# A change to a kernel

A Trainium2 kernel in raw Bass. Each change is traced through the code before it is run; then its result is given, and at the end why.

## The inputs

From the reference program:

~~~python
D_MODEL = 2048
BATCH = 1
SEQ = 512
DEPTH = 1
CHUNK = 64
HEAD_DIM = 128
SWA_Q_HEADS = 8
SWA_KV_HEADS = 2
SWA_GROUP = SWA_Q_HEADS // SWA_KV_HEADS
WINDOW = 128
WINDOW_CHUNKS = WINDOW // CHUNK
FOX_HEADS = 8
Q_BLOCK = 128
ROPE_THETA = 10000.0
D_FF = ((8 * D_MODEL // 3 + 255) // 256) * 256
EPS = 1e-6
NEG_INF = -1e30
SWA_Q_W = SWA_Q_HEADS * HEAD_DIM
SWA_KV_W = SWA_KV_HEADS * HEAD_DIM
FOX_W = FOX_HEADS * HEAD_DIM
IN_WIDTHS = (SWA_Q_W, SWA_KV_W, SWA_KV_W, FOX_W, FOX_W, FOX_W, FOX_HEADS, D_MODEL, D_MODEL)
IN_TOTAL = sum(IN_WIDTHS)
kernel_name = 'hybrid_swa_sink_fox_swiglu_adaln_block'
_drawn_inputs = setup_inputs
def setup_inputs(seed: int = 0) -> dict:
    key = jax.random.key(seed)
    ks = jax.random.split(key, 20)
    L, D = DEPTH, D_MODEL
    def nrm(k, shape, scale):
        return jax.random.normal(k, shape, jnp.float32) * scale
    return {
        'x': nrm(ks[0], (BATCH, SEQ, D), 1.0),
        'c': nrm(ks[1], (BATCH, D), 1.0),
        'w_ada': nrm(ks[2], (L, D, 6 * D), 0.5 * D ** -0.5),
        'b_ada': nrm(ks[3], (L, 6 * D), 0.01),
        'norm1_w': 1.0 + nrm(ks[4], (L, D), 0.02),
        'w_in': nrm(ks[5], (L, D, IN_TOTAL), D ** -0.5),
        'b_forget': 1.0 + nrm(ks[6], (L, FOX_HEADS), 0.5),
        'swa_q_norm_w': 1.0 + nrm(ks[7], (L, HEAD_DIM), 0.02),
        'swa_k_norm_w': 1.0 + nrm(ks[8], (L, HEAD_DIM), 0.02),
        'swa_sinks': nrm(ks[9], (L, SWA_Q_HEADS), 0.5),
        'fox_q_norm_w': 1.0 + nrm(ks[10], (L, HEAD_DIM), 0.02),
        'fox_k_norm_w': 1.0 + nrm(ks[11], (L, HEAD_DIM), 0.02),
        'w_o_swa': nrm(ks[12], (L, SWA_Q_W, D), SWA_Q_W ** -0.5),
        'w_o_fox': nrm(ks[13], (L, FOX_W, D), FOX_W ** -0.5),
        'w_out': nrm(ks[14], (L, D, D), D ** -0.5),
        'norm2_w': 1.0 + nrm(ks[15], (L, D), 0.02),
        'w_ffn_in': nrm(ks[16], (L, D, 2 * D_FF), D ** -0.5),
        'w_ffn_out': nrm(ks[17], (L, D_FF, D), D_FF ** -0.5),
    }
def setup_inputs(seed=0):
    import zlib
    import numpy as np
    out = dict(_drawn_inputs(seed))
    spreads = {}
    factors = {'b_ada': 5.848,
     'norm1_w': 8.0,
     'swa_q_norm_w': 8.0,
     'swa_k_norm_w': 8.0,
     'swa_sinks': 8.0,
     'fox_q_norm_w': 8.0,
     'fox_k_norm_w': 8.0,
     'norm2_w': 8.0}
    for name, (base, spread) in spreads.items():
        noise = np.random.default_rng([zlib.crc32(name.encode()), seed]).standard_normal(out[name].shape)
        drawn = base * np.exp(spread * noise) if base else spread * noise
        out[name] = __import__('jax').numpy.asarray(drawn.astype(out[name].dtype))
    for name, factor in factors.items():
        out[name] = (out[name] * factor).astype(out[name].dtype)
    return out
~~~

## The kernel

This version passes the check below. Parts that the changes do not touch are left out, as marked.

~~~python
from contextlib import ExitStack
import numpy as np
import concourse.bass as bass
from concourse import mybir
P = 128
ALU = mybir.AluOpType
ACT = mybir.ActivationFunctionType
F32 = mybir.dt.float32
F32R = mybir.dt.float32r
D = 2048
S = 512
TB = S // P
KD = D // P
DH = 128
HQ = 8
KVH = 2
GROUP = HQ // KVH
# ... lines 18 to 31 left out
UK = 4
UN = 2 * P
RING = 4
# ... lines 35 to 42 left out
A_R, A_N, A_I = F_R, 8, HQ
B_R, B_N, B_I = A_R + A_N * A_I, 8, HQ
B_LAST = 4
C_R, C_N, C_I = B_R + B_N * (B_I - 1) + B_LAST, 4, D // UN
D_R, D_N, D_I = C_R + C_N * C_I, 8, D // UN // 2
E_R = D_R + D_N * D_I
STEP = KD // UK
ADA0_STEPS = 2 * D // UN
ADA_A, ADA_C = ADA0_STEPS, ADA0_STEPS + 2 * A_I
# ... lines 52 to 58 stand in the diff
CW = BLOCKS * HB
PAIRS = KD // 2
FG = DFF // HB
CHUNKS = (6, 8, 8)
PG = 2
# ... lines 64 to 81 left out
GROUPS = [(c, n, sum(CHUNKS[:c]), CHUNKS[c] // 2) for c in range(len(CHUNKS)) for n in range(OG)]
NG = len(GROUPS)
# ... lines 84 to 111 left out
def build_block(nc, x, c, w_ada, b_ada, norm1_w, w_in, b_forget, swa_q_norm_w, swa_k_norm_w,
                swa_sinks, fox_q_norm_w, fox_k_norm_w, w_o_swa, w_o_fox, w_out, norm2_w,
                w_ffn_in, w_ffn_out, consts, out):
    with ExitStack() as ctx:
        def sem(name):
            return ctx.enter_context(nc.semaphore(name))
        T = 4 * S
        arena_base = (nc.sbuf_base + 31) // 32 * 32
        arena_bytes = nc.sbuf_usable_end - arena_base
        def at(name, offset, cols, dt=F32):
            assert offset + 4 * cols <= arena_bytes, (name, offset, cols)
            return nc.alloc_sbuf_tensor_at(name, [P, cols], dt, offset=arena_base + offset)
        H = 0
        STORE = H + 2 * KD * T
        RAW = STORE + 36 * T
# ... lines 127 to 131 left out
        TAB = FORGET + 2 * T
# ... lines 133 to 147 left out
        rot = at("rot", STORE, 10 * S)
# ... lines 149 to 152 left out
        qf = at("qf", STORE + 20 * T, 8 * S)
        kf = at("kf", STORE + 28 * T, 8 * S)
# ... lines 155 to 220 left out
        fl_hi = at("fl_hi", W4 + 3 * T + 4 * KD * HQ, KD * HQ, F32R)
        fl_lo = at("fl_lo", W4 + 3 * T + 8 * KD * HQ, KD * HQ, F32R)
        BW = TAB + T + 8 * P
        logits = at("logits", BW, 10 * P)
# ... lines 225 to 231 stand in the diff
        fz = at("fz", FORGET, 2 * S)
        banks_2 = [ctx.enter_context(nc.psum_tensor(f"banks{b}", [P, 2 * S], F32)) for b in range(4)]
        bank = [banks_2[b // 2][:, b % 2 * S:(b % 2 + 1) * S] for b in range(8)]
        x_fm = nc.dram_tensor("x_fm", [KD, P, S], F32).ap()
# ... lines 236 to 240 left out
        raw_landed = [sem(f"raw_landed{s}") for s in range(RING)]
        hi_done, lo_done, unit_done = sem("hi_done"), sem("lo_done"), sem("unit_done")
        ada_mac, ada_summed, ada_cols = sem("ada_mac"), sem("ada_summed"), sem("ada_cols")
# ... lines 244 to 261 left out
        f_act, f_dve = sem("f_act"), sem("f_dve")
        y_posts, y_stats, y_chain = sem("y_posts"), sem("y_stats"), sem("y_chain")
        y_squared, y_sq_low, x_sq_done, x_sq_low = sem("y_squared"), sem("y_sq_low"), sem("x_sq_done"), sem("x_sq_low")
        x_posts, x_stats, x_chain = sem("x_posts"), sem("x_stats"), sem("x_chain")
# ... lines 266 to 272 stand in the diff
            sem("p_scaled"), sem("p_turned"), sem("pt_act"), sem("pt_dve"), sem("v_copied"),
            sem("pv_done"), sem("o_hi_done"), sem("o_ready"))
        gate_spilled, gates_landed = sem("gate_spilled"), sem("gates_landed")
        m_step, m_hi_done, m_ready = sem("m_step"), sem("m_hi_done"), sem("m_ready")
        xr_landed = [sem("xr_landed0"), sem("xr_landed1")]
        x2_done, x2_squared, x2_summed = sem("x2_done"), sem("x2_squared"), sem("x2_summed")
        r2_sum, r2_root, r2_ready, h2_scaled = sem("r2_sum"), sem("r2_root"), sem("r2_ready"), sem("h2_scaled")
        r2_kept = sem("r2_kept")
        y_spilled = sem("y_spilled")
        e_raw = [sem(f"e_raw{n}") for n in range(RING)]
# ... lines 283 to 293 left out
        w_in_k = w_in[0].rearrange("(t p) n -> p t n", p=P)
# ... lines 295 to 302 left out
        def tile(t, n, width=S):
            if isinstance(n, int):
                return t[:, n * width:(n + 1) * width]
            return t[:, bass.ds(n * width, width)]
        def col(t, n, k=1):
            return t[:, n:n + k] if isinstance(n, int) else t[:, bass.ds(n, k)]
        def unit(t, u):
            return t[:, (u % RING) * UK * UN:(u % RING + 1) * UK * UN]
        ph_a = dict(r=A_R, n=A_N, it=A_I, u=A_U, ada=ADA_A)
        ph_b = dict(r=B_R, n=B_N, it=B_I, u=B_U, ada=None)
        ph_c = dict(r=C_R, n=C_N, it=C_I, u=C_U, ada=ADA_C)
        ph_d = dict(r=D_R, n=D_N, it=D_I, u=D_U, ada=ADA_D)
        after = {id(a): b for a, b in zip((ph_a, ph_b, ph_c), (ph_b, ph_c, ph_d))}
        def ahead(ph, i, j, last):
            j += LEAD
            n = B_LAST if last and ph is ph_b else ph["n"]
            if j < n:
                return ph, i, j
            if not last:
                return ph, i + 1, j - n
            if ph is ph_d:
# ... lines 324 to 332 stand in the diff
            return tile((rot_r, val_r)[t], i + KVH)
        def sum_squares(dst, hi, low):
            nc.tensor.matmul(dst, lhsT=ones_r[:], rhs=hi, start=True, stop=False)
            return nc.tensor.matmul(dst, lhsT=ones_r[:], rhs=low, start=False, stop=True)
        def each(eng, n, body, start=0):
            if n - start > 1:
                with eng.Fori(start, n - 1) as i:
                    body(i, False)
            body(n - 1, True)
        def y_rotate(eng, y):
# ... lines 343 to 345 left out
            eng.wait_ge(y_chain, n + 1)
            eng.tensor_tensor(hd, tile(rot, y), hd, ALU.mult).then_inc(y_chain, 1)
            eng.wait_ge(y_chain, n + 2)
            eng.tensor_tensor(tmp[0:half], hd[half:DH], sin[half:DH, :], ALU.mult).then_inc(y_chain, 1)
            eng.tensor_tensor(tmp[half:DH], hd[0:half], sin[0:half, :], ALU.mult).then_inc(y_chain, 1)
            eng.wait_ge(y_chain, n + 4)
            eng.tensor_tensor(hd, hd, cos[:], ALU.mult).then_inc(y_chain, 1)
            eng.wait_ge(y_chain, n + 5)
            dst = tile(rot, y) if isinstance(y, int) else rot[:, bass.ds((y - 1) * S + S, S)]
            eng.tensor_tensor(dst, hd, tmp, ALU.add).then_inc(y_chain, 1)
# ... lines 356 to 391 left out
        Y_COLS = {Y11: 0, Y22: 1, Y12: 1, Y21: 0}
# ... lines 393 to 395 left out
        def both(banks):
            return banks_2[banks[0] // 2][:]
        def piece(s, q):
            return mov[:, s * 2 * CW + q * 2 * HB:s * 2 * CW + (q + 1) * 2 * HB]
# ... lines 400 to 408 stand in the diff
        def formed(i, what, d):
            n = 3 * (NV - V0) + 4 * S_BASE[i]
            steps = GROUPS[i][3]
            if what == "t":
# ... lines 413 to 456 left out
        swa_blocks = [list(range(max(qb - 1, 0), qb + 1)) for qb in range(TB)]
# ... lines 458 to 476 left out
        def _(sp):
            sp.dma_start(ident[:], consts[:, 0:P]).then_inc(const_landed, 16)
            def load_x(tb):
                sp.dma_start(x_rows[:, tb * D:(tb + 1) * D], x_tb[tb]).then_inc(x_landed[tb], 16)
            def load(u, src, width=UN):
                dst = unit(w_raw, u).rearrange("p (k n) -> p k n", k=UK)
                sp.dma_start(dst[:, :, 0:width], src).then_inc(raw_landed[u % RING], 32)
            def load_pair(u, kq, col0, col1):
                dst = unit(w_raw, u).rearrange("p (k n) -> p k n", k=UK)
                for t, c0 in enumerate((col0, col1)):
                    sp.dma_start(dst[:, :, t * P:(t + 1) * P],
                                 w_in_k[:, kq * UK:(kq + 1) * UK, bass.ds(c0, P)]).then_inc(raw_landed[u % RING], 16)
            def load_ada(u, kq, c0):
                load(u, w_ada_k[:, kq * UK:(kq + 1) * UK, bass.ds(c0, UN)])
            def split(r):
                sp.wait_ge(lo_done, r + 1)
            def summed(a):
                sp.wait_ge(ada_mac, UK * (a + 1))
            def load_first(p):
                k0 = p * GK
                dst = g_raw[p % 2][:].rearrange("p (k n) -> p k n", k=GK)
                for c0, a, b in ((KA0, 0, 4 * P), (G0 + D + (B_I - 1) * UN, 4 * P, GW)):
                    sp.dma_start(dst[:, :, a:b], w_in_k[:, k0:k0 + GK, c0:c0 + b - a]).then_inc(g_landed[p % 2], 16)
# ... lines 500 to 505 left out
            sp.wait_ge(vec_zeroed, 1)
            for v, r0 in ((c, 0), (norm1_w, KD), (norm2_w, 2 * KD)):
                sp.dma_start(vecrows[r0:r0 + KD, 0:P], v.rearrange("a (r p) -> (a r) p", p=P)).then_inc(vec_landed, 16)
# ... lines 509 to 513 left out
            for n in range(STEP * len(RG)):
                if n >= R_SLOTS:
                    sp.wait_ge(ada_mac, macs_to(n - R_SLOTS))
                load_chunk(n)
                if n in first_behind:
                    p = first_behind[n]
                    if p == 1:
                        sp.wait_ge(xn_ready, KD)
                    if p >= 2:
                        split(p - 2)
                    load_first(p)
            sp.wait_ge(ada_mac, macs_to(STEP * len(RG) - 2))
            with sp.Fori(0, A_I) as i:
                for j in range(A_N):
                    split(A_R + A_N * i + j - 2)
                    if j < 4:
                        load_pair(A_U + 2 * j, j, (i + QF0 // P) * P, (i + KF0 // P) * P)
                    else:
# ... lines 532 to 557 stand in the diff
                    load(D_U + 2 * j, w_out_k[:, (j % 4) * UK:(j % 4 + 1) * UK, bass.ds((j // 4) * UN + i * 2 * UN, UN)])
                    summed(STEP * ADA_D + D_N * i + j - 2)
                    load_ada(D_U + 2 * j + 1, j % STEP, (2 * ADA_D + j // STEP * 2) * P + i * 2 * UN)
            summed(STEP * (ADA_D + 2 * D_I) - 1)
            split(E_R - 1)
            for v, (part, g, s, steps) in enumerate(UNITS):
                if v >= RING:
                    sp.wait_ge(lo_p, v - RING + 1)
                    if v - RING >= V0:
                        sp.wait_ge(sums_done, 3 * (v - RING - V0 + 1))
                dst = e_raw_slot(v).rearrange("p (k n) -> p k n", k=2)
                for half, c0 in enumerate((DFF + g * HB, g * HB)):
                    sp.dma_start(dst[:, :, half * HB:(half + 1) * HB],
                                 w_fi_k[:, 2 * s:2 * s + 2, c0:c0 + HB]).then_inc(e_raw[v % RING], 16)
            def load_w(i, d, k, n, dst, got):
                c, g, p0, steps = GROUPS[i]
                t0, c0 = 2 * (p0 + 2 * d) + k, (2 * g + n) * S
                sp.dma_start(two(dst), w_fo_k[:, t0:t0 + 3:2, c0:c0 + S]).then_inc(got, 16)
            def load_b21(i):
                for d in range(GROUPS[i][3]):
                    sp.wait_ge(lo_p, NV + step_no(i, 3, d) + 1)
                    load_w(i, d, 1, 0, zw[d], x_landed[d])
            for d in range(GROUPS[0][3]):
                sp.wait_ge(lo_p, NV - RING + d + 1)
                sp.wait_ge(sums_done, 3 * (NV - RING + d - V0 + 1))
                load_w(0, d, 0, 0, xw[d], e_raw[d])
            sp.wait_ge(e_unit, NV - 1)
            for d in range(GROUPS[0][3]):
                load_w(0, d, 0, 1, yw[d], raw_landed[d])
            sp.wait_ge(e_unit, NV)
# ... lines 588 to 590 left out
            for i in range(1, NG):
                new = range(GROUPS[i - 1][3], GROUPS[i][3])
                if new:
                    sp.wait_ge(u_ready, FG)
                    sp.wait_ge(u_stored, 16 * FG)
                for d in range(GROUPS[i][3]):
                    if d not in new:
                        sp.wait_ge(lo_p, NV + step_no(i - 1, 4, d) + 1)
                    load_w(i, d, 0, 1, yw[d], raw_landed[d])
                for d in range(GROUPS[i][3]):
                    if d not in new:
                        sp.wait_ge(*formed(i - 1, "n", d))
                    load_w(i, d, 0, 0, xw[d], e_raw[d])
                for d in range(GROUPS[i][3]):
                    if d not in new:
                        sp.wait_ge(lo_p, NV + step_no(i - 1, 6, d) + 1)
                    load_w(i, d, 1, 1, zw[d], x_landed[d])
                load_b21(i)
            c0 = (GROUPS[NG - 1][1] * 2 + Y_COLS[Y21]) * S
            for t in range(2):
                sp.wait_ge(last_steps, 3 + t)
                sp.dma_start(out_tb[TOKENS[Y21] + t][:, c0:c0 + S], tile(y_at(NG - 1, Y21), t)).then_inc(out_stored, 16)
            sp.wait_ge(out_stored, 16 * 2)
            for slot, uses in enumerate((NG, NG, NG + OG - 1, NG - OG)):
                sp.wait_ge(y_stored[slot], 16 * uses)
        @block.tensor
        def _(pe):
# ... lines 618 to 717 left out
            def y_post(y, evicted):
# ... lines 719 to 729 left out
                mm.then_inc(y_posts, 1)
# ... lines 731 to 762 left out
            def weighted_values(blocks, n):
# ... lines 764 to 768 left out
                for kb, b0 in enumerate(starts(queries)):
                    n = len(queries[kb])
                    mm = nc.tensor.matmul(bank[4][:, kb * P:(kb + n) * P], lhsT=v_head[:, kb * P:(kb + 1) * P],
                                          rhs=pt[:, b0 * P:(b0 + n) * P], start=kb == 0, stop=kb == TB - 1,
                                          skip_group_check=True)
                mm.then_inc(pv_done, 1)
            for h in range(B_I):
                late = 1 if h == 0 else 0
                for j in range(B_N if h < B_I - 1 else B_LAST):
# ... lines 778 to 781 left out
                    halves = (range(0, 2), range(2, 4)) if h == 0 and j == 0 else (range(UK),)
                    for n, ks in enumerate(halves):
                        if n:
                            y_post(KVH + HQ - 1, 2 * HQ + 3)
# ... lines 786 to 800 stand in the diff
                    if j == 2 + late:
# ... lines 802 to 815 stand in the diff
                    if j == 6 + late:
                        weighted_values(swa_blocks, 2 * h + 2)
            pe.wait_ge(act_evicted, 34)
            for i in range(C_I):
                for j in range(C_N):
# ... lines 821 to 827 left out
                    gemm(C_R + C_N * i + j, C_R + j, hi, lo, UK * (j % 2),
# ... lines 829 to 835 left out
            for i in range(D_I):
                for j in range(D_N):
                    if j % 4 == 0:
                        pe.wait_ge(m_step, 6 * C_I + 2 + j // 2)
# ... lines 840 to 846 left out
            pe.wait_ge(col_copied, ADA_D + 2 * D_I + 1)
# ... lines 848 to 1023 left out
        def _(act):
            def split(ph, i, j, last):
                at_ = ahead(ph, i, j, last)
                if at_ is None:
                    return
                r, slot, use = numbers(*at_)
                act.wait_ge(raw_landed[slot], use * 32 + 32)
                act.wait_ge(unit_done, r - RING + 1)
                ws = numbers(at_[0], 0, at_[2])[0] % RING
                view = [unit(t, s) for t, s in ((w_raw, slot), (w_hi, ws))]
                nc.scalar.activation(view[1], view[0], ACT.Copy).then_inc(hi_done, 1)
# ... lines 1035 to 1073 left out
            def first_high(p):
# ... lines 1075 to 1077 left out
                nc.scalar.activation(first_hi(p)[:], g_raw[p % 2][:], ACT.Copy).then_inc(hi_done, 1)
            def h_tile(n, k, t, src, a, b, whole):
# ... lines 1080 to 1082 left out
                nc.scalar.activation(tile(h_hi, k), tile(whole, t), ACT.Copy).then_inc(h_hi_done, 1)
# ... lines 1084 to 1086 left out
            nc.scalar.activation(fl_hi[:], fl_raw[:], ACT.Copy).then_inc(fl_hi_done, 1)
# ... lines 1088 to 1117 left out
            def y_evict(y, b, done=None):
# ... lines 1119 to 1122 left out
                nc.scalar.activation(tile(sq, 1), bank[b + 1][:], ACT.Copy).then_inc(done or act_evicted, 1)
            def y_roots(y):
                act.wait_ge(y_posts, y + 1)
                nc.scalar.activation(tile(rs, 0), bank[6][:], ACT.Sqrt, bias=eps[:], scale=1.0 / DH).then_inc(y_rooted, 1)
                nc.scalar.activation(tile(val, y), bank[7][:], ACT.Copy).then_inc(y_stats, 1)
            def spill_x(i):
                for k in (i, i + KD // 2):
                    act.dma_start(x_fm[bass.ds(k, 1)].rearrange("k p s -> p (k s)"), tile(x_raw, k)).then_inc(x_spilled, 16)
# ... lines 1131 to 1141 left out
            for t in range(2):
                nc.scalar.activation(tile(rot, A_I + t), bank[2 + t][:], ACT.Sigmoid).then_inc(gate_out, 1)
# ... lines 1144 to 1147 left out
            act.wait_ge(ada_mac, UK * STEP * ADA0_STEPS)
            split(ph_a, 0, 1 - LEAD, False)
            act.wait_ge(gate_out, 2)
            act.dma_start(gate_fm[KD + 2 * (B_I - 1):KD + 2 * B_I].rearrange("k p s -> p k s"),
                          rot[:, A_I * S:(A_I + 2) * S].rearrange("p (k s) -> p k s", k=2)).then_inc(gate_early, 16)
# ... lines 1153 to 1159 left out
            nc.scalar.activation(fk_rows[:], fk_set[:], ACT.Copy).then_inc(f_dve, 1)
# ... lines 1161 to 1168 left out
            def heads(i, last):
                for j in range(A_N):
# ... lines 1171 to 1173 left out
                    if j == 1:
                        act.wait_ge(x_chain, 4 * i + 4)
                        act.wait_ge(y_chain, 6 * i + 6)
                        y_roots(i + 1)
                    if j == 4:
# ... lines 1179 to 1187 left out
                        nc.scalar.activation(tile(kf, i), bank[3][:], ACT.Identity,
                                             scale=wx[:, 1:2]).then_inc(act_evicted, 1)
                    if j == 5:
                        act.wait_ge(x_posts, i + 1)
                        act.wait_ge(y_chain, 6 * i + 12)
# ... lines 1193 to 1198 left out
                        copy_cols(ADA_A + 2 * i + 1)
                act.wait_ge(unit_done, A_R + A_N * i + 8)
                y_evict(i + KVH, 0)
            each(act, A_I, heads)
# ... lines 1203 to 1208 stand in the diff
                    w = slice(b0 * P, (b0 + len(blocks[qb])) * P)
                    ex = nc.scalar.activation(logits[:, w], logits[:, w], ACT.Exp, bias=negmax[:, qb:qb + 1],
                                              accum_out=rowsum[:, qb:qb + 1])
                if h is not None:
# ... lines 1213 to 1219 left out
            def high_output(dst, n):
                act.wait_ge(pv_done, n + 2)
                nc.scalar.activation(dst, bank[4][:], ACT.Copy).then_inc(o_hi_done, 1)
            def swa_turned(h):
                act.wait_ge(p_turned, 2 * h + 2)
                nc.scalar.activation(pt[:, 4 * P:7 * P], bank[6][:, 0:3 * P], ACT.Copy).then_inc(pt_act, 1)
            def head_pair(h, last):
                for j in range(B_LAST if last else B_N):
# ... lines 1228 to 1233 stand in the diff
                        nc.scalar.activation(pt[:, 7 * P:10 * P], bank[6][:, 0:3 * P], ACT.Copy).then_inc(pt_act, 1)
                    if j == 4:
                        high_output(tile(of_hi, h), 2 * h + 1)
# ... lines 1237 to 1242 stand in the diff
                    act.wait_ge(unit_done, B_R + B_N * h + B_LAST)
                    gate(2, 0, last_gates)
                    high_output(tile(of_hi, h), 2 * h + 1)
                    exponentials(swa_blocks, 2 * h + 2, h)
                    return
                high_output(tile(oa_hi, h), 2 * h + 2)
                act.wait_ge(unit_done, B_R + B_N * h + 8)
                act.wait_ge(gate_spilled, 32 * h + 16)
                gate(0, 1)
            each(act, B_I, head_pair)
            def merge(i, last):
                for j in range(C_N):
                    split(ph_c, i, j, last)
                    if isinstance(i, int) and i == 0 and j == 0:
# ... lines 1257 to 1262 left out
                for t in range(2):
                    nc.scalar.activation(tile(h_hi, 2 * i + t), tile(gates, t), ACT.Copy).then_inc(m_hi_done, 1)
            merge(0, False)
            each(act, C_I, merge, 1)
            def high_p(v):
                act.wait_ge(e_raw[v % RING], raw_landed_at(v))
# ... lines 1269 to 1272 left out
                if v < V0:
                    nc.scalar.activation(blk(slot_hi(v), 0, 4), e_raw_slot(v), ACT.Copy).then_inc(hi_p, 1)
                else:
                    nc.scalar.activation(blk(slot_hi(v), 0, 3), blk(e_raw_slot(v), 1, 3), ACT.Copy).then_inc(hi_p, 1)
            def high_s(v):
                act.wait_ge(sums_done, 3 * (v - V0) + 3)
                nc.scalar.activation(blk(slot_hi(v), 3, 4), sums(v)[:], ACT.Copy).then_inc(hi_s, 1)
# ... lines 1280 to 1299 left out
            def first_blocks():
                b = blocks_of[0]
                for n, cols in enumerate((slice(0, HB), slice(HB, 2 * HB))):
# ... lines 1303 to 1307 left out
                    nc.scalar.activation(dst, blk(b, 2 * n), ACT.Copy).then_inc(h2_hi, 1)
# ... lines 1309 to 1313 left out
                nc.scalar.activation(pairs[1][:, 0:3:2, :], pairs[0][:, 1:4:2, :], ACT.Copy).then_inc(h2_hi, 1)
                nc.scalar.activation(r2[:], bank[3][:], ACT.Copy).then_inc(r2_kept, 1)
# ... lines 1316 to 1325 left out
            def h2_high(s):
# ... lines 1327 to 1333 left out
                nc.scalar.activation(blk(mov_hi(s), 0, 3), blk(b, 1, 3), ACT.Copy).then_inc(h2_hi, 1)
            def h2_high_t(s):
                act.wait_ge(h2_comb, 3 * s + 3)
                nc.scalar.activation(blk(mov_hi(s), 3, 4), blk(blocks_of[s % 2], 4, 4), ACT.Copy).then_inc(h2_hi_t, 1)
# ... lines 1338 to 1346 left out
            def evict(g):
                act.wait_ge(prod_done, 6 * (g - PG) + 1)
                act.wait_ge(u_ready, g)
                nc.scalar.activation(blk(b0, 4, 2), bank[0][:], ACT.Copy).then_inc(ev_act, 1)
                act.wait_ge(prod_done, 6 * (g - PG) + 5)
                nc.scalar.activation(blk(b0, 0, 2), bank[4][:], ACT.Copy).then_inc(ev_act, 1)
# ... lines 1353 to 1356 left out
            def u_high(g):
# ... lines 1358 to 1362 left out
                nc.scalar.activation(u_stage[:].rearrange("p (b h n) -> p b h n", b=BLOCKS, h=2)[:, :, 0, :],
                                     blk(b0, 1, 7).rearrange("p (b n) -> p b n", b=BLOCKS), ACT.Copy).then_inc(u_hi_done, 1)
            def high_2(q):
# ... lines 1366 to 1378 left out
                nc.scalar.activation(hi_ring[q % RING2][:], source[:], ACT.Copy).then_inc(hi_p, 1)
            def begin_y(i, idx):
# ... lines 1381 to 1387 left out
                nc.scalar.activation(y_at(i, ADDED[idx])[:], both(pair(i, PRODUCTS[idx][2])), ACT.Copy).then_inc(ev_act, 1)
# ... lines 1389 to 1451 left out
        def _(dve):
            v = nc.vector
            def split(ph, i, j, last):
                at_ = ahead(ph, i, j, last)
                if at_ is None:
                    return
                r, slot, use = numbers(*at_)
                dve.wait_ge(hi_done, r + 1)
                ws = numbers(at_[0], 0, at_[2])[0] % RING
                raw, hi, lo = [unit(t, s) for t, s in ((w_raw, slot), (w_hi, ws), (w_lo, ws))]
                v.tensor_tensor(lo, raw, hi.bitcast(F32), ALU.subtract).then_inc(lo_done, 1)
                p, ii, jj = at_
                if p["ada"] is not None:
                    acc = ada_acc if p is ph_a else ada_acc2
# ... lines 1466 to 1472 stand in the diff
                    wk, ck = w[:, k * UN:(k + 1) * UN], cact[:, kq * UK + k:kq * UK + k + 1]
                    if kq == 0 and k < 2:
                        if k == 0:
                            dve.wait_ge(ada_summed, s + (2 if strict else 1))
                        v.tensor_scalar(acc, wk, ck, None, ALU.mult).then_inc(ada_mac, 1)
                    else:
                        dve.wait_ge(ada_mac, s * STEP * UK + kq * UK + k - 1)
                        v.scalar_tensor_tensor(out=acc, in0=wk, scalar=ck, in1=acc, op0=ALU.mult,
                                               op1=ALU.add).then_inc(ada_mac, 1)
# ... lines 1482 to 1501 left out
            def ramp_mac(p, m):
# ... lines 1503 to 1507 left out
                if m < 2 and p == 0:
                    v.tensor_scalar(acc, wk, ck, None, ALU.mult).then_inc(ada_mac, RG[p])
                elif m >= 2:
                    if p and m < 4:
                        dve.wait_ge(ramp_begun, 2 * (p - 1) + m - 1)
                    else:
                        dve.wait_ge(ada_mac, UK * STEP * RG0[p] + RG[p] * (2 if p and m == 4 else m - 1))
                    v.scalar_tensor_tensor(out=acc, in0=wk, scalar=ck, in1=acc, op0=ALU.mult, op1=ALU.add
                                           ).then_inc(ada_mac, RG[p] * (2 if p and m < 4 else 1))
# ... lines 1517 to 1520 left out
            def h_low(k):
                dve.wait_ge(h_hi_done, k + 1)
                v.tensor_tensor(tile(h_lo, k), tile(full, k % 2), tile(h_hi, k).bitcast(F32),
                                ALU.subtract).then_inc(h_ready, 1)
# ... lines 1525 to 1531 left out
            def forget_low():
                dve.wait_ge(fl_hi_done, 1)
                v.tensor_tensor(fl_lo[:], fl_raw[:], fl_hi[:].bitcast(F32), ALU.subtract).then_inc(fl_ready, 1)
# ... lines 1535 to 1537 left out
            for p in range(len(RG)):
# ... lines 1539 to 1548 left out
                dve.wait_ge(ada_mac, macs_to(STEP * p + STEP - 1))
# ... lines 1550 to 1566 left out
            def y_norm(y):
                dve.wait_ge(y_rooted, y + 1)
                v.reciprocal(tile(rs, 0), tile(rs, 0)).then_inc(y_chain, 1)
# ... lines 1570 to 1574 left out
            def forget():
                dve.wait_ge(f_act, 2)
                v.scalar_tensor_tensor(out=z, in0=z, scalar=0.0, in1=f0, op0=ALU.min,
                                       op1=ALU.subtract).then_inc(f_dve, 1)
# ... lines 1579 to 1591 left out
            def heads(i, last, first=False):
                for j in range(A_N):
# ... lines 1594 to 1608 left out
                    if j == 5:
                        for t in range(2):
                            dve.wait_ge((x_rooted, x_stats)[t], i + 1)
                            v.reciprocal(tile(rs, t), tile(rs, t)).then_inc(x_chain, 1)
                        dve.wait_ge(x_chain, 4 * i + 6)
                        for t, hd in enumerate((qf, kf)):
                            v.tensor_tensor(tile(hd, i), tile(hd, i), tile(rs, t), ALU.mult).then_inc(x_chain, 1)
                y_low(i + KVH)
            heads(0, False, True)
            each(dve, A_I, heads, 1)
# ... lines 1619 to 1626 stand in the diff
                if h is not None:
                    dve.wait_ge(sink_set, h + 1)
                dve.wait_ge(s_done, n)
                v.memset(negmax[:], 0.0)
                for qb, b0 in enumerate(starts(blocks)):
                    bk, c0 = where[qb]
                    w = len(blocks[qb]) * P
                    wide = mask.shape[1]
                    v.tensor_tensor_reduce(out=logits[:, b0 * P:b0 * P + w], in0=bank[bk][:, c0:c0 + w],
                                           in1=mask[:, wide - w:wide], scale=1.0, scalar=-3.0e38, op0=ALU.add,
                                           op1=ALU.max, accum_out=rowmax[:, qb:qb + 1]).then_inc(s_stats, 1)
                dve.wait_ge(s_stats, stats)
                if h is None:
# ... lines 1640 to 1653 left out
            def low_output(dst, hi, n):
                dve.wait_ge(o_hi_done, n)
                v.tensor_tensor(dst, bank[4][:], hi.bitcast(F32), ALU.subtract).then_inc(o_ready, 1)
# ... lines 1657 to 1659 left out
            def head_pair(h, last):
                v.tensor_copy(sinkcol[:], col(sinks, h)).then_inc(sink_set, 1)
                for j in range(B_LAST if last else B_N):
                    if last and j == 1:
                        masked(fox_blocks, fox_at, foxmask, 2 * h + 1, 8 * h + 4)
                    split(ph_b, h, j, last)
                    if not last and j == 1:
# ... lines 1667 to 1672 stand in the diff
                    if j == 4:
                        masked(swa_blocks, swa_at, swamask, 2 * h + 2, 8 * h + 8, h)
# ... lines 1675 to 1680 stand in the diff
                    low_output(tile(of_lo, h), tile(of_hi, h), 2 * h + 1)
                    masked(swa_blocks, swa_at, swamask, 2 * h + 2, 8 * h + 8, h)
                    normalise(swa_blocks, 2 * h + 2, h)
                    return
                low_output(tile(oa_lo, h), tile(oa_hi, h), 2 * h + 2)
                dve.wait_ge(pv_done, 2 * h + 4)
                forget_rows(h + 1)
            each(dve, B_I, head_pair)
            def merge(i, last):
                def gated(t4, b):
                    v.tensor_tensor(tile(gates, t4), bank[b][:], tile(gates, t4), ALU.mult).then_inc(m_step, 1)
                for j in range(C_N):
                    split(ph_c, i, j, last)
                    if isinstance(i, int) and i == 0 and j == 0:
# ... lines 1695 to 1697 left out
                    if j == 2:
                        dve.wait_ge(unit_done, C_R + C_N * i + 2)
# ... lines 1700 to 1702 left out
                dve.wait_ge(unit_done, C_R + C_N * i + 4)
# ... lines 1704 to 1708 left out
                for t in range(2):
                    dve.wait_ge(m_hi_done, 2 * i + t + 1)
                    v.tensor_tensor(tile(h_lo, 2 * i + t), tile(gates, t), tile(h_hi, 2 * i + t).bitcast(F32),
                                    ALU.subtract).then_inc(m_ready, 1)
            merge(0, False)
            each(dve, C_I, merge, 1)
            def residual(i, q):
                d = 2 * i + q
                dve.wait_ge(unit_done, D_R + D_N * i + 4 * q + 4)
# ... lines 1718 to 1722 left out
            def sum_first(v):
                dve.wait_ge(e_raw[v % RING], raw_landed_at(v))
# ... lines 1725 to 1740 left out
            def low_p(v):
                dve.wait_ge(hi_p, v + 1)
                n, b = (4, 0) if v < V0 else (3, 1)
                nc.vector.tensor_tensor(blk(slot_lo(v), 0, n), blk(e_raw_slot(v), b, n),
                                        blk(slot_hi(v), 0, n).bitcast(F32), ALU.subtract).then_inc(lo_p, 1)
            def low_s(v):
                dve.wait_ge(hi_s, v - V0 + 1)
                nc.vector.tensor_tensor(blk(slot_lo(v), 3, 4), sums(v)[:],
                                        blk(slot_hi(v), 3, 4).bitcast(F32), ALU.subtract).then_inc(lo_s, 1)
# ... lines 1750 to 1757 left out
            dve.wait_ge(mod_ready, ADA_C + 1)
# ... lines 1759 to 1772 left out
            def first_lows():
                b, h = blocks_of[0], mov_hi(0)
                dve.wait_ge(h2_hi, 1)
                v.tensor_tensor(q12[0][:, HB:2 * HB], blk(b, 0), q12[0][:, 0:HB].bitcast(F32), ALU.subtract).then_inc(q_ready, 1)
                dve.wait_ge(h2_hi, 2)
                v.tensor_tensor(blk(mov_lo(0), 1), blk(b, 2), blk(h, 1).bitcast(F32), ALU.subtract).then_inc(q_ready, 1)
# ... lines 1779 to 1788 left out
            def comb_first(b, counter, n):
                v.tensor_tensor(blk(b, 4, 2).rearrange("p (b n) -> p b n", b=2),
                                blk(b, 0)[:, None, :].to_broadcast([P, 2, HB]),
                                blk(b, 1, 2).rearrange("p (b n) -> p b n", b=2), ALU.subtract).then_inc(counter, 1)
            def comb_second(b, counter, n):
                dve.wait_ge(counter, n + 1)
                v.tensor_tensor(blk(b, 6), blk(b, 1), blk(b, 5), ALU.subtract).then_inc(counter, 1)
            def comb_third(b, counter, n):
                dve.wait_ge(counter, n + 2)
                v.tensor_tensor(blk(b, 7), blk(b, 3), blk(b, 6), ALU.subtract).then_inc(counter, 1)
# ... lines 1799 to 1979 left out
            for q, (i, idx, d) in enumerate(STEPS):
# ... lines 1981 to 2012 left out
                j, before = (i, idx - 1) if idx else (i - 1, 6)
                if d == 2 and j >= 0:
                    add_y(j, before)
                if j >= 0 and GROUPS[j][0] == LAST_C and before >= 3 and d == last_d:
                    gate_2(j, ADDED[before])
                j, before = (i, idx - 2) if idx >= 2 else (i - 1, idx + 5)
                if j >= 0 and GROUPS[j][0] == LAST_C and before >= 3 and d == 0:
                    add_residual(j, ADDED[before])
            add_last()
        @block.gpsimd
        def _(pool):
            g = nc.gpsimd
            pool.sem_inc(ada_summed, 2 + ADA0_STEPS)
            pool.sem_inc(act_evicted, 3)
            for s in (ada_cols, y_stats):
                pool.sem_inc(s, 1)
            pool.sem_inc(mod_ready, 1 + ADA0_STEPS)
            pool.sem_inc(col_copied, 1 + ADA0_STEPS)
            for s in (h_ready, pv_done, o_ready, m_ready, x2_summed):
                pool.sem_inc(s, 2)
            pool.sem_inc(x_chain, 4)
            pool.sem_inc(x2_done, 4)
            pool.sem_inc(m_step, 6)
            def add_halves(s, accs, s_set):
                pool.wait_ge(ada_mac, s * (STEP * UK) + STEP * UK)
                pool.wait_ge(ada_cols, s + 1)
                even, odd = (accs[:, (2 * s_set + n) * UN:(2 * s_set + n + 1) * UN] for n in range(2))
                g.tensor_tensor(ada_sum[:], even, odd, ALU.add).then_inc(ada_summed, 1)
# ... lines 2041 to 2043 left out
            def step(s, accs, s_set, ct):
                add_halves(s, accs, s_set)
                add_bias(s, ct)
            with pool.Fori(0, A_I) as i:
# ... lines 2048 to 2061 stand in the diff
                    g.tensor_copy(v_head[:], val[:, bass.ds(((h // GROUP) if q else (h + KVH)) * S, S)]
                                  ).then_inc(v_copied, 1)
                    if last and q == 1:
                        continue
                    pool.wait_ge(act_evicted, 2 * h + 20 + q)
# ... lines 2067 to 2077 stand in the diff
            pool.wait_ge(pv_done, 2 * HQ + 2)
            with pool.Fori(0, C_I) as i:
                pool.wait_ge(m_ready, 2 * i + 2)
                for q in range(2):
                    pool.dma_start(gates[:, 2 * q * S:(2 * q + 2) * S].rearrange("p (k s) -> p k s", k=2),
                                   gate_fm[bass.ds(2 * i + q * KD, 2)].rearrange("k p s -> p k s")
                                   ).then_inc(gates_landed, 16)
                step(ADA_C + i, ada_acc2, 0, 2 * ADA_C + 2 * i)
# ... lines 2086 to 2191 left out
~~~

## The check

Each version is built for the chip and then run in the instruction-level simulator with its race detector on. The run must end, and the outputs must be finite and agree with the reference within bounds. A version can fail by a data race, a semaphore race, a deadlock, NaN or inf, wrong values, a read of memory that it has not written, or a refusal by the build. The simulator fills memory that was never written with NaN and refuses most reads of bytes that still belong to an earlier tile.

## Change 1, to the kernel above

~~~diff
--- before.py
+++ after.py
@@ -52,7 +52,8 @@
 ADA_D = ADA_C + C_I
 A_U = 0
 B_U = A_U + 2 * A_N * A_I
-C_U = B_U + B_N * (B_I - 1) + B_LAST
+B_UNITS = B_N * (B_I - 1) + B_LAST
+C_U = B_U + 2 * B_UNITS
 D_U = C_U + 2 * C_N * C_I
 HB = 2 * P
 BLOCKS = 7
@@ -225,7 +226,8 @@
         pt = at("pt", BW + 40 * P, 10 * P)
         v_head = at("v_head", BW, S)
         gst = at("gst", BW + 80 * P, 2 * S)
-        q_fox = at("q_fox", BW + 40 * P, S)
+        k_hi, k_lo = at("k_hi", RAW + 2 * T, S, F32R), at("k_lo", RAW + 3 * T, S, F32R)
+        q_lo, q_hi = at("q_lo", RAW + 6 * T, S, F32R), at("q_hi", RAW + 7 * T, S, F32R)
         fq_head = at("fq_head", BW + 40 * P + T, S, F32R)
         q_swa = at("q_swa", BW + 80 * P + T, S)
         gates = at("gates", W4, 4 * S)
@@ -266,7 +268,7 @@
         masks_landed = sem("masks_landed")
         fl_landed, fl_hi_done, fl_ready = sem("fl_landed"), sem("fl_hi_done"), sem("fl_ready")
         y0_done, first_evicted, ramp_mod = sem("y0_done"), sem("first_evicted"), sem("ramp_mod")
-        q_copied, fq_done = sem("q_copied"), sem("fq_done")
+        qk_hi, qk_ready, fq_done = sem("qk_hi"), sem("qk_ready"), sem("fq_done")
         s_done, s_stats, negmax_done, p_done, sums_added, rinv_done = (
             sem("s_done"), sem("s_stats"), sem("negmax_done"), sem("p_done"), sem("sums_added"), sem("rinv_done"))
         p_scaled, p_turned, pt_act, pt_dve, v_copied, pv_done, o_hi_done, o_ready = (
@@ -324,9 +326,8 @@
                 return None
             return after[id(ph)], 0, j - n
         def numbers(ph, i, j):
-            k = 2 if ph["ada"] is not None else 1
-            u = ph["u"] + k * j
-            return ph["r"] + ph["n"] * i + j, u % RING, u // RING + i * (k * ph["n"] // RING)
+            u = ph["u"] + 2 * j
+            return ph["r"] + ph["n"] * i + j, u % RING, u // RING + i * (2 * ph["n"] // RING)
         def y_sq_hi(y):
             return tile(val_r, y)
         def x_sq_hi(i, t):
@@ -400,9 +401,11 @@
         def x_landed_2(i, d):
             before = sum(1 for g in GROUPS[:i] if g[3] > d)
             return e_raw[d], 32 * NV // RING + 16 * (before + 1)
+        def skipped(u):
+            return 32 * (2 * B_UNITS // RING) if u % 2 else 0
         def y_landed_2(i, d):
             before = sum(1 for g in GROUPS[:i] if g[3] > d)
-            return raw_landed[d], 32 * ((D_U + 2 * D_N * D_I) // RING) + 16 * (before + 1)
+            return raw_landed[d], 32 * ((D_U + 2 * D_N * D_I) // RING) - skipped(d) + 16 * (before + 1)
         def z_landed_2(i, d, half):
             before = sum(1 for g in GROUPS[:i] if g[3] > d)
             return x_landed[d], 16 * (2 * before + half + 2)
@@ -532,26 +535,28 @@
                         load_pair(A_U + 2 * j, j - 4, QA0 + i * P, VF0 + i * P)
                     summed(STEP * ADA_A + A_N * i + j - 2)
                     load_ada(A_U + 2 * j + 1, j % STEP, (2 * ADA_A + j // STEP * 2) * P + i * 2 * UN)
-            summed(STEP * ADA_C - 1)
-            split(B_R - 1)
             def load_gates(i, n):
                 for j in range(n):
-                    split(B_R + B_N * i + j - RING)
+                    split(B_R + B_N * i + j - 2)
                     c0 = G0 + (j // 4) * D + i * UN
-                    load(B_U + j, w_in_k[:, (j % 4) * UK:(j % 4 + 1) * UK,
+                    load(B_U + 2 * j, w_in_k[:, (j % 4) * UK:(j % 4 + 1) * UK,
                                          c0:c0 + UN] if isinstance(i, int) else
                          w_in_k[:, (j % 4) * UK:(j % 4 + 1) * UK, bass.ds(c0, UN)])
             with sp.Fori(0, B_I - 1) as i:
                 load_gates(i, B_N)
             load_gates(B_I - 1, B_LAST)
-            split(C_R - 1)
-            with sp.Fori(0, C_I) as i:
+            def load_merge(i):
                 for j in range(C_N):
                     split(C_R + C_N * i + j - 2)
                     w = (w_of_k, w_oa_k)[j // 2]
                     load(C_U + 2 * j, w[:, (j % 2) * UK:(j % 2 + 1) * UK, bass.ds(i * UN, UN)])
+                    if isinstance(i, int) and j == 0:
+                        sp.wait_ge(s_done, 2 * HQ - 1)
                     summed(STEP * ADA_C + C_N * i + j - 2)
                     load_ada(C_U + 2 * j + 1, j, 2 * ADA_C * P + i * UN)
+            load_merge(0)
+            with sp.Fori(1, C_I) as i:
+                load_merge(i)
             with sp.Fori(0, D_I) as i:
                 for j in range(D_N):
                     split(D_R + D_N * i + j - 2)
@@ -786,15 +791,16 @@
                         gemm(B_R + B_N * h + j, B_R + j, h_hi, h_lo, UK * (j % 4),
                              ((2, 3), (0, 1))[j // 4], j % 4 == 0, j % 4 == 3, ks=ks)
                     if j == late:
-                        pe.wait_ge(q_copied, 2 * h + 1)
+                        pe.wait_ge(qk_ready, 2 * h + 1)
                         pe.wait_ge(fq_done, h + 1)
                         pe.wait_ge(o_ready, 2 * h + 2)
                         pe.wait_ge(y_stats, KVH + HQ + 1)
                         pe.wait_ge(col_copied, ADA_C + 1)
                         for qb in range(TB):
                             n = (qb + 1) * P
-                            nc.tensor.matmul(bank[4 + qb][:, 0:n], lhsT=q_fox[:, qb * P:(qb + 1) * P],
-                                             rhs=kf[:, bass.ds(h * S, n)], start=True, stop=False)
+                            for qs, ks in ((q_hi, k_hi), (q_hi, k_lo), (q_lo, k_hi)):
+                                nc.tensor.matmul(bank[4 + qb][:, 0:n], lhsT=qs[:, qb * P:(qb + 1) * P], rhs=ks[:, 0:n],
+                                                 start=ks is k_hi and qs is q_hi, stop=False)
                             mm = nc.tensor.matmul(bank[4 + qb][:, 0:n], lhsT=fq_head[:, qb * P:(qb + 1) * P],
                                                   rhs=fk_rows[:, 0:n], start=False, stop=True)
                         mm.then_inc(s_done, 1)
@@ -802,14 +808,19 @@
                         probabilities(fox_pt, 2 * h + 1)
                     if j == 3 + late:
                         weighted_values(fox_blocks, 2 * h + 1)
-                        pe.wait_ge(q_copied, 2 * h + 2)
+                        pe.wait_ge(*((qk_ready, 2 * h + 2) if h < B_I - 1 else (qk_hi, 2 * h + 2)))
                         for qb in range(TB):
                             bk, c0 = swa_at[qb]
-                            kb = swa_blocks[qb]
-                            mm = nc.tensor.matmul(bank[bk][:, c0:c0 + len(kb) * P],
-                                                  lhsT=q_swa[:, qb * P:(qb + 1) * P],
-                                                  rhs=rot[:, bass.ds((h // GROUP) * S + kb[0] * P, len(kb) * P)],
-                                                  start=True, stop=True)
+                            kb, n = swa_blocks[qb][0] * P, len(swa_blocks[qb]) * P
+                            if h == B_I - 1:
+                                mm = nc.tensor.matmul(bank[bk][:, c0:c0 + n], lhsT=q_swa[:, qb * P:(qb + 1) * P],
+                                                      rhs=rot[:, (h // GROUP) * S + kb:(h // GROUP) * S + kb + n],
+                                                      start=True, stop=True)
+                                continue
+                            for qs, ks in ((q_hi, k_hi), (q_hi, k_lo), (q_lo, k_hi)):
+                                mm = nc.tensor.matmul(bank[bk][:, c0:c0 + n], lhsT=qs[:, qb * P:(qb + 1) * P],
+                                                      rhs=ks[:, kb:kb + n], start=ks is k_hi and qs is q_hi,
+                                                      stop=qs is q_lo)
                         mm.then_inc(s_done, 1)
                     if j == 5 + late:
                         probabilities(swa_pt, 2 * h + 2)
@@ -1203,6 +1214,11 @@
             act.wait_ge(x_chain, 4 * A_I + 4)
             act.wait_ge(y_chain, 6 * (KVH + HQ - 1))
             y_roots(KVH + HQ - 1)
+            def high_qk(q, k):
+                nc.scalar.activation(q_hi[:], q, ACT.Copy)
+                nc.scalar.activation(k_hi[:], k, ACT.Copy).then_inc(qk_hi, 1)
+            act.wait_ge(ada_mac, UK * STEP * ADA_C)
+            high_qk(tile(qf, 0), tile(kf, 0))
             def exponentials(blocks, n, h=None):
                 act.wait_ge(negmax_done, n)
                 for qb, b0 in enumerate(starts(blocks)):
@@ -1228,6 +1244,13 @@
                     split(ph_b, h, j, last)
                     if j == 1:
                         exponentials(fox_blocks, 2 * h + 1)
+                        if last:
+                            act.wait_ge(gate_spilled, 32 * h)
+                            nc.scalar.activation(q_swa[:], tile(rot, h + KVH), ACT.Copy).then_inc(qk_hi, 1)
+                        else:
+                            if isinstance(h, int) and h == 0:
+                                act.wait_ge(y_chain, 6 * (KVH + HQ))
+                            high_qk(tile(rot, h + KVH), tile(rot, h // GROUP))
                     if j == 3:
                         act.wait_ge(p_turned, 2 * h + 1)
                         nc.scalar.activation(pt[:, 4 * P:7 * P], bank[5][:, 0:3 * P], ACT.Copy)
@@ -1237,6 +1260,8 @@
                         exponentials(swa_blocks, 2 * h + 2, h)
                         act.wait_ge(unit_done, B_R + B_N * h + 4)
                         gate(2, 0)
+                    if j == 5:
+                        high_qk(tile(qf, h + 1), tile(kf, h + 1))
                     if j == 6:
                         swa_turned(h)
                 if last:
@@ -1466,7 +1491,7 @@
                     mac(p["ada"] + p["n"] // STEP * ii + jj // STEP, jj % STEP, p["u"] + 2 * jj + 1,
                         ii * (2 * p["n"] // RING), acc, jj // STEP % 2, p is not ph_a)
             def mac(s, kq, u, uses, accs, s_set, strict):
-                dve.wait_ge(raw_landed[u % RING], (u // RING + uses) * 32 + 32)
+                dve.wait_ge(raw_landed[u % RING], (u // RING + uses) * 32 + 32 - (skipped(u) if strict else 0))
                 w = unit(w_raw, u)
                 for k in range(UK):
                     acc = accs[:, (2 * s_set + k % 2) * UN:(2 * s_set + k % 2 + 1) * UN]
@@ -1619,8 +1644,13 @@
             y_norm(KVH + HQ - 1)
             def forget_rows(h):
                 v.tensor_scalar(fq_head[:], fq_rows[:].bitcast(F32), col(sel, h), None, ALU.mult).then_inc(fq_done, 1)
+            def low_qk(q, k, n):
+                dve.wait_ge(qk_hi, n)
+                v.tensor_tensor(q_lo[:], q, q_hi[:].bitcast(F32), ALU.subtract)
+                v.tensor_tensor(k_lo[:], k, k_hi[:].bitcast(F32), ALU.subtract).then_inc(qk_ready, 1)
             dve.wait_ge(f_dve, 8)
             forget_rows(0)
+            low_qk(tile(qf, 0), tile(kf, 0), 1)
             y_rotate(dve, KVH + HQ - 1)
             def masked(blocks, where, mask, n, stats, h=None):
                 dve.wait_ge(masks_landed, 32)
@@ -1667,6 +1697,8 @@
                         masked(fox_blocks, fox_at, foxmask, 2 * h + 1, 8 * h + 4)
                     if j == 2:
                         normalise(fox_blocks, 2 * h + 1)
+                        if not last:
+                            low_qk(tile(rot, h + KVH), tile(rot, h // GROUP), 2 * h + 2)
                     if j == 3:
                         dve.wait_ge(p_turned, 2 * h + 1)
                         v.tensor_copy(pt[:, 0:4 * P], bank[7][:]).then_inc(pt_dve, 1)
@@ -1675,6 +1707,7 @@
                     if j == 5:
                         low_output(tile(of_lo, h), tile(of_hi, h), 2 * h + 1)
                         normalise(swa_blocks, 2 * h + 2, h)
+                        low_qk(tile(qf, h + 1), tile(kf, h + 1), 2 * h + 3)
                     if j == 6:
                         swa_turned(h)
                 if last:
@@ -2048,14 +2081,10 @@
                 s = ADA_A + 2 * i
                 step(s, ada_acc, 0, 2 * ADA_A + 4 * i)
                 step(s + 1, ada_acc, 1, 2 * ADA_A + 4 * i + 2)
-            pool.wait_ge(y_posts, KVH + HQ)
-            pool.wait_ge(x_chain, 4 * HQ + 4)
-            g.tensor_copy(q_fox[:], tile(qf, 0)).then_inc(q_copied, 1)
             pool.wait_ge(y_chain, 6 * (KVH + HQ))
             c0 = P + 2 * S
             pool.dma_start(foxmask[:], consts[:, c0:c0 + S]).then_inc(masks_landed, 16)
             pool.dma_start(swamask[:], consts[:, c0 + S:c0 + S + 2 * P]).then_inc(masks_landed, 16)
-            g.tensor_copy(q_swa[:], tile(rot, KVH)).then_inc(q_copied, 1)
             def spills(h, last):
                 for q in range(2):
                     pool.wait_ge(p_turned, 2 * h + 1 + q)
@@ -2067,11 +2096,6 @@
                     staged = xn[:, (KD - 2) * S:KD * S] if last else gst[:]
                     pool.dma_start(gate_fm[bass.ds(2 * h + q * KD, 2)].rearrange("k p s -> p k s"),
                                    staged.rearrange("p (k s) -> p k s", k=2)).then_inc(gate_spilled, 16)
-                if not last:
-                    pool.wait_ge(pv_done, 2 * h + 4)
-                    g.tensor_copy(q_fox[:], tile(qf, h + 1)).then_inc(q_copied, 1)
-                    pool.wait_ge(gate_spilled, 32 * h + 32)
-                    g.tensor_copy(q_swa[:], tile(rot, h + 1 + KVH)).then_inc(q_copied, 1)
             each(pool, B_I, spills)
             pool.wait_ge(gate_spilled, 32 * B_I - 16)
             pool.wait_ge(gate_early, 16)
~~~

### Trace

1. The diff, hunk by hunk.
   - Constants: `C_U = B_U + 2 * B_UNITS`.
   - Buffers: `q_fox` goes. `k_hi`, `k_lo` come at RAW+2T and RAW+3T, `q_lo`, `q_hi` at RAW+6T and RAW+7T.
   - Semaphores: `q_copied` becomes `qk_hi` and `qk_ready`.
   - `numbers`: stride 2 for every phase. `skipped(u)` corrects odd-slot counts in `y_landed_2` and in `mac`.
   - SP: phase B loads even units only, `split(... - 2)`; two waits before B and one before C go; `load_merge(0)` gains a wait on `s_done`.
   - PE: three-product scores from hi/lo operands, except the last SWA head.
   - ACT: `high_qk` initially, at j==1 and at j==5; the last head copies `q_swa`.
   - DVE: `low_qk` initially, at j==2 and at j==5.
   - Pool: all q copies go, with their waits on `y_posts`, `x_chain`, `pv_done` and `gate_spilled`.

2. Do the new buffers lie only in ring slots that phase B leaves free? A unit is UK*UN*4 = 4096 B = 2T, so slot 1 is RAW+2T..4T and slot 3 is RAW+6T..8T, with `w_raw` taken to start at RAW (its line is left out). B_U = 2*8*8 = 128, and 128+2j gives slots 0 and 2 only. B_UNITS = 8*7+4 = 60, so C_U = 248, again slot 0. The placement holds.

3. Do the landing counts hold? For even slots, B adds 2*8/4 = 4 uses per head, and `numbers` gives that. For odd slots A has 32 uses, or 1024. The first C ada unit is 249: 62*32+32-960 = 1056 = 1024+32. `skipped` = 32*(120//4) = 960 is right, and the final `y_landed_2` subtracts the same amount. These counts agree.

4. SP slot reuse: unit r shares its slot with r-2, and `split(B_R + B_N * i + j - 2)` asks for `lo_done` of r-2. The first B unit follows A j=6 (u=12, slot 0). C0 (slot 0) follows B head 7 j=2, u=128+112+4=244, slot 0, r = C_R-2. The removed `split(C_R - 1)` is not needed.

5. The removed `summed(STEP * ADA_C - 1)` kept the odd slots from being overwritten. ACT now has `act.wait_ge(ada_mac, UK * STEP * ADA_C)` before the first `high_qk`, so every phase A mac has read its slot.

6. When C ada loads return to slots 1 and 3, are q and k still read? The last use is head 7's fox scores, s_done = 15, and `sp.wait_ge(s_done, 2 * HQ - 1)` stands before the first ada load. Head 7's SWA scores use `q_swa` and `rot`. Could this wait deadlock? s_done 15 needs gemm (7,0), qk_ready 15 from head 6 and other head 6 results, none of them from C. SP issues C0's even load before the wait. No cycle shows, though LEAD's value is left out.

7. Handshake of hi and lo. qk_hi is 1 at the start, 2h+2 after j==1 and 2h+3 after j==5; DVE waits for those values; PE waits for qk_ready 2h+1 and 2h+2. ACT overwrites `q_hi` at j==1 after `exponentials(fox)`, which waits on negmax, hence on s_done 2h+1, hence on PE's reads. At j==5 the SWA chain gives the same. For head 7, PE uses qk_hi 16. All thresholds match.

8. `if isinstance(h, int) and h == 0:` in ACT never fires, because `each` passes a Fori register for heads 0 to 6. Is a source of `high_qk` then unordered? At h=0 it reads rot tiles 2 and 0, and ACT already waited for y_chain 6*9 = 54, which covers both. Later tiles follow DVE's `y_rotate`, which precedes `masked` and its negmax. The missing wait is harmless.

9. PSUM: each fox qb has its own bank. SWA blocks may share one, but each three-product group ends before the next starts, so a later start clears no open sum. Operands are F32R pairs, as in the existing hi/lo matmuls.

10. Pool, initial removal: `y_chain` 60 follows x_chain and y_posts for y=9, so the mask loads stay ordered.

11. Pool, the per-head removal. `gst` is at BW+80P with 2S columns, so 2T bytes; `q_swa` is its upper half. Per head, Pool starts two DMAs out of `gst`, each adding 16 to `gate_spilled`. Before, Pool waited `gate_spilled, 32 * h + 32`, then copied the next `q_swa` and raised `q_copied`. Head h+1's SWA scores needed that, and ACT's `exponentials(swa_blocks, ...)` needed the scores. Thus ACT's `gate(2, 0)` at j==4 of head h+1 came after head h's second spill had landed. What orders it now?

12. Take heads 0 and 1. In head 0, ACT waits `gate_spilled, 16`, then `gate(0, 1)` fills `gst`; Pool starts the q=1 DMA, whose end makes 32. In head 1, ACT runs to j==4, waits `unit_done, B_R + B_N * h + 4`, and calls `gate(2, 0)`, refilling `gst`. No printed wait for 32 precedes it. The next is `32 * h + 16` = 48, after that write. The new `act.wait_ge(gate_spilled, 32 * h)` stands under `if last`, where the gates go to `last_gates`.

13. Could another path carry it? Pool's head 1 `v_head` copy follows the issue of that DMA, and PE's values follow the copy. That orders issue only: the Trainium skill's DMA page says landing is known only by the full completion count. The body of `gate` is left out, but its calls pass no h with which to form 32*h, and its second call has its own wait outside. The write of `gst` against the DMA's read stays open for heads 1 to 6.

14. Remaining places: Pool's `v_head` overwrites need `p_turned`, which PE raises after the earlier values, so the lost `pv_done` wait closes. `q_swa` in head 7 waits for 224 = 32*7, covering all earlier spills.

15. Weighing: counts, slots, scores and handshakes close. The one open place is the reuse of `gst` by `gate(2, 0)` while the prior head's second spill may still read it; its order lived in the removed Pool waits. The forecast is a data race reported in head 1, with the unseen `gate` body as the chief doubt.

Verdict before the run: it fails with a data race (chance of passing: 27 in 100).

### Result

The version failed with a data race.

~~~text
RaceCondition: Single-core race (core 0)
WRITE(gst_155) without proper synchronization with prior op READ(gst_155) that updates gate_spilled to 32, but this WRITE only waited on gate_spilled >= 16. The prior op is SDMA packets on SWDGE queue 0 (qPoolDynamic) engines 0,1,2,3,4,5,6,7,8,9,10,11,12,13,14,15 (#3 on engine 0).
Prior Instruction I-25885 :  PL DMACopy out=[dt.float32@gate_fm_set:R[Pool_tmp_25883][[512, 128], [65536, 2], [1, 512]], R64[Pool_bcreg1_lo:Pool_bcreg1_hi]] in=[dt.float32@gst_155_set:[[1024, 128], [512, 2], [1, 512]], R64[Pool_bcreg1_lo:Pool_bcreg1_hi]] queue=qPoolDynamic mode=Copy oob_is_err=True cce_op=AluOpType.bypass single_packet=False ant_dge_precooked=False  update:S[gate_spilled]+=16
Current Instruction I-18556 : ACT Activation wait:S[unit_done]>=R[Activation_tmp_18533] out=[dt.float32@gst_155_set:[[1024, 128], [1, 512]]] in=[dt.float32@banks1_set:[[1024, 128], [1, 512]], 0, 1, 0] func=ActivationFunctionType.Sigmoid 
~~~

## Trying a fix

Steps 11 to 13 found this. The message's READ is Pool's q=1 spill of head 0, which takes `gate_spilled` to 32; its WRITE is the Sigmoid of `gate(2, 0)` in head 1, covered only to 16. ACT needs the completed count `32 * h` there, without restoring Pool's copies.

~~~diff
--- before.py
+++ after.py
@@ -1260,4 +1260,5 @@
                         exponentials(swa_blocks, 2 * h + 2, h)
                         act.wait_ge(unit_done, B_R + B_N * h + 4)
+                        act.wait_ge(gate_spilled, 32 * h)
                         gate(2, 0)
                     if j == 5:
~~~

At head h the count `32 * h` covers both spills of every earlier head, so the refill of `gst` follows their reads. Head 0 waits for zero. The next increment needs `act_evicted` at `2 * h + 20`, likely raised by this same gate, so it follows the wait. The awaited spill needs only head h-1's `p_turned` and gate, so no cycle appears. A second fault hidden in left-out lines is the main remaining risk. Chance of passing: 85 in 100.

The patched version passed the check.

The run confirms that ACT's wait for `32 * h` orders the reported refill of `gst` after the earlier spills. It is a real wait for completed reads, so it cures the fault; the patched version was not run on a chip. The hi/lo scores stay and Pool's copies stay removed; the overlap that the wait rules out is the race itself. The last head's `q_swa` copy already had its wait. That the gate raises `act_evicted` was a guess at left-out lines.

## Why change 1 failed

The deciding rule is the Trainium skill's DMA page: data movement is known complete only from the full semaphore count. Before the change, Pool's wait for `32 * h + 32` reached `gate(2, 0)` through `q_copied`, PE's SWA scores and `negmax_done`. A chip has no other order here either, so a late spill could store the next head's gates. Whether timing would expose it is not run.

The trace in hindsight. Steps 11 to 13 decided it, and they hold. Step 13 leaned on the left-out body of `gate`, inferring from its calls that it held no wait for the earlier spill; the result settles that doubt for the reported write. Step 2's assumption that `w_raw` starts at RAW and step 6's unknown LEAD rested on left-out lines; the patched version keeps those lines, and its check found no race or deadlock there. The places that step 14 closed, `v_head` and head 7's `q_swa`, also stay unchanged in the patched version, which passed.

To carry over. When a change removes instructions together with their waits, list every removed wait and each later access, read or write, that relied on it, directly or through a chain of semaphores, and check whether another chain still orders it; here a staging buffer's refill was ordered after its outgoing DMA only through Pool's removed wait for `gate_spilled`.
